# A change to a kernel

A Trainium2 kernel in raw Bass. Each change is traced through the code before it is run; then its result is given, and at the end why.

## The inputs

From the reference program:

~~~python
D_MODEL = 1024
BATCH = 1
SEQ = 256
DEPTH = 1
HEAD_DIM = 64
SB_HEADS = 8
SB_WIDTH = SB_HEADS * HEAD_DIM
RG_BLOCKS = 4
RG_BLOCK_DIM = 64
RG_WIDTH = RG_BLOCKS * RG_BLOCK_DIM
CA_HEADS = 4
CA_WIDTH = CA_HEADS * HEAD_DIM
D_MIX = SB_WIDTH + RG_WIDTH + CA_WIDTH
D_IN = 3 * SB_WIDTH + 2 * RG_WIDTH + CA_WIDTH
IN_SPLITS = (SB_WIDTH, 2 * SB_WIDTH, 3 * SB_WIDTH, 3 * SB_WIDTH + RG_WIDTH, 3 * SB_WIDTH + 2 * RG_WIDTH)
MEM_LEN = 256
CONV_WIDTH = 4
LRU_C = 8.0
SB_BLOCK = 128
N_EXPERTS = 64
TOP_K = 8
N_GROUPS = 8
TOPK_GROUPS = 4
D_EXPERT = 256
D_SHARED = 256
ROUTED_SCALE = 2.5
RMS_EPS = 1e-6
kernel_name = 'hybrid_stickbreak_rglru_memxattn_moe'
_drawn_inputs = setup_inputs
def setup_inputs(seed: int = 0) -> dict:
    key = jax.random.key(seed)
    ks = jax.random.split(key, 28)
    f = jnp.float32
    L = DEPTH
    def nrm(k, shape, fan_in):
        return jax.random.normal(k, shape, f) * fan_in ** -0.5
    def gain(k, shape):
        return 1.0 + 0.02 * jax.random.normal(k, shape, f)
    def small(k, shape):
        return 0.02 * jax.random.normal(k, shape, f)
    u = jax.random.uniform(ks[11], (L, RG_WIDTH), f, 0.9, 0.999)
    a0 = u ** (1.0 / LRU_C)
    lru_lambda = jnp.log(a0) - jnp.log1p(-a0)
    return {
        'x': jax.random.normal(ks[0], (BATCH, SEQ, D_MODEL), f),
        'mem': jax.random.normal(ks[1], (BATCH, MEM_LEN, D_MODEL), f),
        'norm_mix_g': gain(ks[2], (L, D_MODEL)),
        'norm_mem_g': gain(ks[3], (L, D_MODEL)),
        'w_in': nrm(ks[4], (L, D_MODEL, D_IN), D_MODEL),
        'conv_w': nrm(ks[5], (L, CONV_WIDTH, RG_WIDTH), CONV_WIDTH),
        'conv_b': small(ks[6], (L, RG_WIDTH)),
        'w_rgate': nrm(ks[7], (L, RG_BLOCKS, RG_BLOCK_DIM, RG_BLOCK_DIM), RG_BLOCK_DIM),
        'b_rgate': small(ks[8], (L, RG_WIDTH)),
        'w_igate': nrm(ks[9], (L, RG_BLOCKS, RG_BLOCK_DIM, RG_BLOCK_DIM), RG_BLOCK_DIM),
        'b_igate': small(ks[10], (L, RG_WIDTH)),
        'lru_lambda': lru_lambda,
        'w_mem_kv': nrm(ks[12], (L, D_MODEL, 2 * CA_WIDTH), D_MODEL),
        'q_norm_g': gain(ks[13], (L, HEAD_DIM)),
        'k_norm_g': gain(ks[14], (L, HEAD_DIM)),
        'g_out_sb': gain(ks[15], (L, SB_WIDTH)),
        'g_out_rg': gain(ks[16], (L, RG_WIDTH)),
        'g_out_ca': gain(ks[17], (L, CA_WIDTH)),
        'w_out': nrm(ks[18], (L, D_MIX, D_MODEL), D_MIX),
        'norm_ffn_g': gain(ks[19], (L, D_MODEL)),
        'w_router': nrm(ks[20], (L, D_MODEL, N_EXPERTS), D_MODEL),
        'router_bias': 0.01 * jax.random.normal(ks[21], (L, N_EXPERTS), f),
        'w_gate_e': nrm(ks[22], (L, N_EXPERTS, D_MODEL, D_EXPERT), D_MODEL),
        'w_up_e': nrm(ks[23], (L, N_EXPERTS, D_MODEL, D_EXPERT), D_MODEL),
        'w_down_e': nrm(ks[24], (L, N_EXPERTS, D_EXPERT, D_MODEL), D_EXPERT),
        'w_gate_sh': nrm(ks[25], (L, D_MODEL, D_SHARED), D_MODEL),
        'w_up_sh': nrm(ks[26], (L, D_MODEL, D_SHARED), D_MODEL),
        'w_down_sh': nrm(ks[27], (L, D_SHARED, D_MODEL), D_SHARED),
    }
def setup_inputs(seed=0):
    import zlib
    import numpy as np
    out = dict(_drawn_inputs(seed))
    spreads = {}
    factors = {'b_rgate': 3.591, 'b_igate': 2.779}
    for name, (base, spread) in spreads.items():
        noise = np.random.default_rng([zlib.crc32(name.encode()), seed]).standard_normal(out[name].shape)
        drawn = base * np.exp(spread * noise) if base else spread * noise
        out[name] = __import__('jax').numpy.asarray(drawn.astype(out[name].dtype))
    for name, factor in factors.items():
        out[name] = (out[name] * factor).astype(out[name].dtype)
    return out
~~~

## The kernel

This version passes the check below. Parts that the changes do not touch are left out, as marked.

~~~python
import concourse.bass as bass
from concourse import mybir
from contextlib import ExitStack
def hybrid_decoder_layer(
    nc: bass.Bass,
    x, mem, norm_mix_g, norm_mem_g, w_in, conv_w, conv_b, w_rgate, b_rgate, w_igate, b_igate, lru_lambda,
    w_mem_kv, q_norm_g, k_norm_g, g_out_sb, g_out_rg, g_out_ca, w_out, norm_ffn_g, w_router, router_bias,
    w_gate_e, w_up_e, w_down_e, w_gate_sh, w_up_sh, w_down_sh, out,
):
    F32, F32R, BF16, I32 = mybir.dt.float32, mybir.dt.float32r, mybir.dt.bfloat16, mybir.dt.int32
    ALU = mybir.AluOpType
    ACT = mybir.ActivationFunctionType
    AX = mybir.AxisListType
    P = 128
    _, SEQ, D = x.shape
    NT = SEQ // P
    KD = D // P
    HD = 64
    SB, RG, CA = 512, 256, 256
    SB_HEADS, CA_HEADS = SB // HD, CA // HD
    NE, GROUPS, DE = w_router.shape[2], 8, w_gate_e.shape[3]
    EG = NE // GROUPS
    KH = DE // P
    SLOTS = 64
    PAIRS = NE // 2
# ... lines 26 to 28 left out
    RING = 4
    WARM_UP = 8
    KB = 1024
    base = (nc.sbuf_base + 31) // 32 * 32
# ... lines 33 to 37 left out
    def at(name, offset, shape, dt=F32):
# ... lines 39 to 49 left out
    ring_gu = [at(f"ring_gu{s}", o_ring + 24 * KB * s, [P, 2, KD, DE]) for s in range(RING)]
    ring_d = [at(f"ring_d{s}", o_ring + 24 * KB * s + 16 * KB, [P, KH, D]) for s in range(RING)]
# ... lines 52 to 85 left out
    yhi = at("yhi", o_R + 16 * KB, [P, D], F32R)
    ylo = at("ylo", o_R + 20 * KB, [P, D], F32R)
# ... lines 88 to 97 left out
    pick = [at(f"pick{b}", o_V + 4 * KB * b, [P, NT, 8 * SLOTS], F32R) for b in range(2)]
# ... lines 99 to 110 left out
    ov_xg = at("ov_xg", o_O + 8 * KB, [P, KD, P])
    g_ffn = at("g_ffn", o_O + 12 * KB + 2080 + 2 * KB, [P, D])
    rt = Space(o_O + 8 * KB)
# ... lines 114 to 118 left out
    rt = Space(o_O + 12 * KB)
    score = rt("score", [P, NT, NE])
    choice = rt("choice", [P, NT, NE])
    rt = Space(o_O + 12 * KB + 2080 + 6 * KB)
    cand = rt("cand", [P, NT, NE])
    repl = rt("repl", [P, NT, NE])
    gatew = rt("gatew", [P, NT, NE])
    rt = Space(o_O + 12 * KB + 2080 + 8 * KB)
    e_h = rt("e_h", [P, KH, P])
    e_sg = rt("e_sg", [P, DE])
# ... lines 129 to 136 stand in the diff
    ones_b = r("ones_b", [P, P], BF16)
    vecs = r("vecs", [42, P])
    vec = r("vec", [P, 42])
    zeros = r("zeros", [P, SEQ])
    iota1 = r("iota1", [P, SEQ + SLOTS])
    wg_r = r("wg_r", [P, 2, HD])
# ... lines 143 to 149 stand in the diff
    lam = r("lam", [P, 8, 2])
    mx = r("mx", [P, 2, 4])
# ... lines 152 to 159 stand in the diff
        ps = ctx.enter_context(nc.psum_tensor("ps", [P, 8, 512], F32))
        U, T, Y, ACC = 0, 1, (2, 3), (4, 5, 6, 7)
        (
            x_loaded, mem_loaded, vec_loaded, wg_loaded, wV_loaded, kv_loaded, wo_loaded, x1_loaded,
            gffn_loaded, rt_loaded, rb_loaded, consts, zeroed, ssq_act, std_act, xn_dve, vec_ps, vec_dve,
# ... lines 165 to 176 stand in the diff
            rt_loaded rb_loaded consts zeroed ssq_act std_act xn_dve vec_ps vec_dve xT_ps xT_act xT_dve
# ... lines 178 to 188 stand in the diff
        wR_loaded = [ctx.enter_context(nc.semaphore(f"wR_loaded{g}")) for g in range(3)]
        gu_loaded = [ctx.enter_context(nc.semaphore(f"gu_loaded{i}")) for i in range(RING)]
        d_loaded = [ctx.enter_context(nc.semaphore(f"d_loaded{i}")) for i in range(RING)]
        block = ctx.enter_context(nc.Block())
        owner = ["act" if n % 2 == 0 else "dve" for n in range(18)]
# ... lines 194 to 214 left out
        def slot(j):
            return (j + 1) % RING
        def fills(it, j):
            return 4 * it + (j + 1) // RING + 1
# ... lines 219 to 223 left out
        def _(sp):
            def cols(c, n):
                return w_in[0][:, c:c + n].rearrange("(k p) n -> p k n", p=P)
            sp.dma_start(x_in[:], x[0].rearrange("(t p) d -> p t d", p=P)).then_inc(x_loaded, 16)
# ... lines 228 to 230 left out
            for v, n in ((norm_mix_g[0], 8), (norm_mem_g[0], 8), (g_out_sb[0], 4), (g_out_rg[0], 2), (g_out_ca[0], 2),
                         (conv_w[0].rearrange("t c -> (t c)"), 8), (conv_b[0], 2), (b_rgate[0], 2), (b_igate[0], 2),
                         (lru_lambda[0], 2)):
                sp.dma_start(vecs[at_row:at_row + n, :], rows(v, n)).then_inc(vec_loaded, 16)
                at_row += n
            for i, v in enumerate((q_norm_g[0], k_norm_g[0])):
                for half in range(2):
                    sp.dma_start(vecs[QN + i:QN + i + 1, half * HD:(half + 1) * HD], rows(v, 1)).then_inc(vec_loaded, 16)
            for g in range(4):
                sp.dma_start(wA[g][:], cols(256 * g, 256)).then_inc(wA_loaded[g], 16)
            sp.dma_start(mem_in[:], mem[0].rearrange("(t p) d -> p t d", p=P)).then_inc(mem_loaded, 16)
            sp.dma_start(wV[:], cols(2 * SB, SB)).then_inc(wV_loaded, 16)
            for g in (2, 0, 1):
                if g == 0:
                    sp.dma_start(w_kv[:], w_mem_kv[0].rearrange("(k p) n -> p k n", p=P)).then_inc(kv_loaded, 16)
                sp.dma_start(wR[g][:], cols(3 * SB + 256 * g, 256)).then_inc(wR_loaded[g], 16)
            sp.wait_ge(unit_ps, 10)
            load_expert(sp, 1, w_gate_e[0, 0], w_up_e[0, 0], w_down_e[0, 0])
            sp.wait_ge(unit_ps, 14)
            sp.dma_start(wo[:], w_out[0].rearrange("(k p) n -> p k n", p=P)).then_inc(wo_loaded, 16)
            sp.wait_ge(o_ps, SB_HEADS)
            load_expert(sp, 0, w_gate_sh[0], w_up_sh[0], w_down_sh[0])
            sp.wait_ge(unit_ps, 20)
            for e in (1, 2):
# ... lines 255 to 266 stand in the diff
                        n = slot(2 * half + side)
                        sp.dma_start(ring_gu[n][:, 0], w_gate_e[0, bass.ds(e, 1)].rearrange("o (p k) n -> p (o k) n", k=KD)).then_inc(gu_loaded[n], 16)
                        sp.dma_start(ring_gu[n][:, 1], w_up_e[0, bass.ds(e, 1)].rearrange("o (p k) n -> p (o k) n", k=KD)).then_inc(gu_loaded[n], 16)
                    sp.wait_ge(y_ps, 2 * p + 2)
# ... lines 271 to 276 stand in the diff
                    sp.wait_ge(out_dve, 2 * t + half + 1)
                    c = slice(half * 512, (half + 1) * 512)
                    sp.dma_start(out[0, t * P:(t + 1) * P, c], x1[:, t, c]).then_inc(stored, 16)
            sp.wait_ge(stored, 16 * 2 * NT)
        @block.gpsimd
        def _(pool):
            chain = [0]
            def link(ins):
                chain[0] += 1
                ins.then_inc(pool_chain, 1)
                pool.wait_ge(pool_chain, chain[0])
            def diagonal(t, value_off, cmp, lo, n):
                return pool.affine_select(out=t, in_=t, compare_op=cmp, fill=value_off, base=lo, pattern=[[-1, n]],
                                          channel_multiplier=1)
            pool.memset(stat[:, 14:15], 0.0).then_inc(consts, 1)
            link(pool.memset(ident[:], 0.0))
            link(pool.memset(zeros[:], 0.0))
            link(pool.memset(ones[:], 1.0))
# ... lines 295 to 301 stand in the diff
            link(pool.iota(iota1[:], pattern=[[1, SEQ + SLOTS]], base=1, channel_multiplier=0,
                           allow_small_or_imprecise_dtypes=True))
            pool.memset(grp[:], HUGE).then_inc(consts, 1)
            pool.wait_ge(memT_ps, 4)
            for b in range(2):
# ... lines 307 to 309 left out
            pool.memset(stat[:, 15:16], 0.0).then_inc(zeroed, 1)
            for kind, h in walk:
# ... lines 312 to 314 left out
                for t, off in ((keep[h % 2], 1.0), (beta[h % 2], 0.0)):
                    for c in (0, 2):
                        last = pool.affine_select(out=t[:, c * P:(c + 1) * P], in_=t[:, c * P:(c + 1) * P],
                                                  compare_op=ALU.is_gt, fill=off, base=0, pattern=[[-1, P]],
                                                  channel_multiplier=1)
# ... lines 320 to 327 left out
            pool.tensor_tensor(y_sq[:, 0, :], y_sq[:, 0, :], y_sq[:, 1, :], ALU.add).then_inc(ysum_pool, 1)
# ... lines 329 to 338 left out
        def _(act):
            chain = [0]
            def link(ins):
                chain[0] += 1
                ins.then_inc(act_chain, 1)
                act.wait_ge(act_chain, chain[0])
# ... lines 345 to 369 left out
            def evac(n):
# ... lines 371 to 385 left out
                else:
                    dst, bias = (rg_r, BR) if n == 20 else (rg_i, BI)
# ... lines 388 to 467 left out
            act.wait_ge(rg_dve, 1)
# ... lines 469 to 484 left out
            for t in range(NT):
                act.wait_ge(rt_ps, t + 1)
                nc.scalar.activation(score[:, t, :], ps[:, 4 + t, 0:NE], ACT.Sigmoid).then_inc(score_act, 1)
                act.wait_ge(s_gu_ps, t + 1)
                nc.scalar.activation(s_sg[:, t, :], ps[:, 6 + t, 0:DE], ACT.Silu).then_inc(s_sg_act, 1)
            for t in range(NT):
                nc.scalar.copy(xhi[:, t], xn2[:, t]).then_inc(split_act, 1)
# ... lines 492 to 520 stand in the diff
                    act.wait_ge(pt_ps, p + 2)
                    nc.scalar.copy(S[j % 2][:], ps[:, T, 0:SEQ]).then_inc(S_act, 1)
                    act.wait_ge(gslot_dve, 2 * p + 2)
                    for half in range(2):
                        act.wait_ge(y_ps, 2 * p + half + 1)
                        nc.scalar.mul(yhi[:, half * 512:(half + 1) * 512], ps[:, Y[half], :],
# ... lines 527 to 536 stand in the diff
            def link(ins):
                chain[0] += 1
                ins.then_inc(dve_chain, 1)
                dve.wait_ge(dve_chain, chain[0])
            def mean_eps(col, n_ssq):
                dve.wait_ge(ssq_act, n_ssq)
                nc.vector.tensor_scalar(stat[:, col + 2:col + 4], stat[:, col:col + 2], 1.0 / D, EPS, ALU.mult,
                                        ALU.add).then_inc(xn_dve, 1)
# ... lines 545 to 578 left out
            def evac(n):
                dve.wait_ge(unit_ps, n + 1)
                b = ps[:, n % 4, :]
                if n < 8:
                    dst, src = qk[:, n, :], b[:, 0:SEQ]
                elif n < 10:
                    dst, src = v_sb[:, n - 8, :], b
                elif n < 12:
                    dst, src = ca_raw[:, 0, n - 10, :], b[:, 0:CA]
                elif n < 14:
                    link(nc.vector.tensor_copy(v_ca[:, n - 12, :], b[:, CA:2 * CA]))
                    dst, src = ca_raw[:, 1, n - 12, :], b[:, 0:CA]
                elif n < 16:
                    dst, src = xpad[:, n - 14, 3:3 + SEQ], b[:, 0:SEQ]
                elif n < 18:
                    dst, src = gate[:, n - 16, :], b[:, 0:SEQ]
# ... lines 595 to 794 left out
            def shared_hidden(t):
                dve.wait_ge(s_sg_act, t + 1)
                nc.vector.tensor_tensor(s_h[:, t].rearrange("q k p -> q p k"), s_sg[:, t, :].rearrange("q (p k) -> q p k", k=KH),
                                        ps[:, 6 + t, DE:2 * DE].rearrange("q (p k) -> q p k", k=KH), ALU.mult).then_inc(s_h_dve, 1)
# ... lines 799 to 807 left out
            def shared_evac(t):
                dve.wait_ge(s_hT_ps, t + 1)
                nc.vector.tensor_copy(s_hT[:, :, t * P:(t + 1) * P],
                                      ps[:, t, 0:KH * P].rearrange("p (k q) -> p k q", k=KH)).then_inc(s_hT_dve, 1)
# ... lines 812 to 816 left out
            dve.wait_ge(count_ps, 1)
            link(nc.vector.scalar_tensor_tensor(posm[:], ps[:, 3, 0:NT * NE].rearrange("p (t e) -> p t e", t=NT), 1.0,
                                                repl[:], ALU.add, ALU.mult))
            def build_pick(o, buf):
                for t in range(NT):
                    nc.vector.tensor_tensor(
                        pick[buf][:, t, :].rearrange("p (e s) -> p e s", s=SLOTS),
                        iota1[:, 0:SLOTS].unsqueeze(1).to_broadcast([P, 8, SLOTS]),
                        posm[:, t, bass.ds(8 * o, 8)].unsqueeze(2).to_broadcast([P, 8, SLOTS]),
# ... lines 826 to 837 stand in the diff
            link(nc.vector.tensor_tensor(gatew[:], repl[:], score[:], ALU.mult))
            link(nc.vector.reduce_sum(stat[:, 4:6], gatew[:], AX.X))
            link(nc.vector.tensor_scalar(stat[:, 4:6], stat[:, 4:6], 1e-20, None, ALU.add))
# ... lines 841 to 892 stand in the diff
            def octets(it, gather_last):
                for j in range(8):
                    p, o, q, ob = 8 * it + j, 2 * it + j // 4, j % 4, j // 4
                    more = ob == 0 or gather_last
                    if q == 0 and more:
                        dve.wait_ge(pt_ps, p + 1)
# ... lines 899 to 905 stand in the diff
                    dve.wait_ge(hT_ps, p + 1)
                    hidden_T(hTs_dve)
                    dve.wait_ge(S_act, p + 2)
                    slot_gates(gslot[:, j % 2:j % 2 + 1], gslot_dve)
                    dve.wait_ge(gslot_dve, 2 * p + 2)
                    for half in range(2):
                        dve.wait_ge(yhi_act, 2 * p + half + 2)
                        c = slice(half * 512, (half + 1) * 512)
                        nc.vector.scalar_tensor_tensor(ylo[:, c], ps[:, Y[half], :], gslot[:, j % 2:j % 2 + 1],
# ... lines 915 to 926 stand in the diff
        def _(pe):
            mm = nc.tensor.matmul
            pe.wait_ge(consts, 2)
            for _ in range(WARM_UP):
                mm(ps[:, 0, 0:SEQ], ident[:], zeros[:], start=True, stop=True)
            pe.wait_ge(vec_loaded, 16 * 14)
            nc.tensor.transpose(ps[:, 3, 0:42], vecs[:], ident[0:42, 0:42]).then_inc(vec_ps, 1)
            def transposes(src, b0, sem):
                for k in range(KD):
# ... lines 936 to 938 left out
                    if k % 2:
                        last.then_inc(sem, 1)
            pe.wait_ge(xn_dve, 3)
            transposes(lambda t, k: xn[:, t, k * P:(k + 1) * P], 4, xT_ps)
            def unit(n):
# ... lines 944 to 983 left out
                elif n < 22:
# ... lines 985 to 987 left out
                    for c in range(2):
                        for half in range(2):
                            rws = slice(half * HD, (half + 1) * HD)
                            last = mm(b[rws, c * SEQ:(c + 1) * SEQ], w[rws, c, :], xc[rws, c, :], start=True, stop=True)
                elif n < 26:
                    h = n - 22
                    rws = slice(h % 2 * HD, (h % 2 + 1) * HD)
# ... lines 995 to 1012 left out
            for kind, n in walk:
# ... lines 1014 to 1018 left out
                elif kind == "z":
# ... lines 1020 to 1026 left out
                    rws = slice(n % 2 * HD, (n % 2 + 1) * HD)
# ... lines 1028 to 1130 left out
            pe.wait_ge(gu_loaded[0], 32)
# ... lines 1132 to 1139 left out
            pe.wait_ge(route_dve, 2)
# ... lines 1141 to 1145 left out
            mm(pb[:, 2 * NE:3 * NE], ones_b[:], picked[:, 1, :], start=False, stop=True).then_inc(count_ps, 1)
            pe.wait_ge(d_loaded[0], 16)
            pe.wait_ge(score_act, 2)
# ... lines 1149 to 1151 left out
            shared_down(1, 0)
            shared_down(1, 1).then_inc(s_down_ps, 1)
            def gather_chunk(k, buf, bank):
                for i, (part, t) in enumerate(((xhi, 0), (xhi, 1), (xlo, 0), (xlo, 1))):
                    last = mm(ps[:, bank, :], part[:, t, k, :], pick[buf][:, t, :], start=i == 0, stop=i == 3)
# ... lines 1157 to 1163 stand in the diff
                gather_chunk(k, 0, Y[k % 2])
            def gate_up(rows_a, rows_b, na, nb, sem, gathered=None):
                for k in range(KD):
                    if gathered is not None:
                        pe.wait_ge(xg_act if k % 2 == 0 else xg_dve, gathered + (k // 2 + 1))
                    for side, (lhs, n) in enumerate(((rows_a, na), (rows_b, nb))):
                        last = mm(ps[side * SLOTS:(side + 1) * SLOTS, U, :], lhs(k), ring_gu[n][:, :, k, :],
                                  start=k == 0, stop=k == KD - 1)
                last.then_inc(sem, 2)
            def hidden_T(h, sem):
                for kk in range(KH):
                    last = nc.tensor.transpose(ps[:, U, kk * P:(kk + 1) * P], h[:, kk, :], ident[:])
                last.then_inc(sem, 1)
            def slots_T(picks, gate_cols, sem):
                for t in range(NT):
                    nc.tensor.transpose(ps[:, T, t * P:(t + 1) * P], picks(t).bitcast(F32), ident[:])
                for t in range(NT):
                    last = mm(ps[:, T, SEQ:SEQ + 4], picks(t), gate_cols(t), start=t == 0, stop=t == NT - 1)
                last.then_inc(sem, 1)
            def down(na, nb, sem):
                for half in range(2):
                    for kk in range(KH):
                        for side, n in enumerate((na, nb)):
                            last = mm(ps[side * SLOTS:(side + 1) * SLOTS, Y[half], :],
                                      e_hT[:, kk, side * SLOTS:(side + 1) * SLOTS],
                                      ring_d[n][:, kk, half * 512:(half + 1) * 512], start=kk == 0, stop=kk == KH - 1)
                    last.then_inc(sem, 1)
            def scatter(to_token, hi, lo, sem=None, final=False):
                for t in range(NT):
                    for half in range(2):
                        for i, y in enumerate((hi, lo)):
                            last = mm(ps[:, ACC[2 * t + half], :], to_token[:, t * P:(t + 1) * P],
                                      y[:, half * 512:(half + 1) * 512], start=False, stop=final and i == 1,
                                      skip_group_check=True)
                        if final:
# ... lines 1199 to 1227 stand in the diff
                    na, nb = slot(2 * j), slot(2 * j + 1)
                    more = ob == 0 or gather_last
                    pe.wait_ge(gu_loaded[na], 32 * fills(it, 2 * j))
                    pe.wait_ge(gu_loaded[nb], 32 * fills(it, 2 * j + 1))
                    pe.wait_ge(hTs_dve, p + 1)
                    c = 2 * q * SLOTS
                    gate_up(lambda k: xg[ob][:, k, c:c + SLOTS], lambda k: xg[ob][:, k, c + SLOTS:c + 2 * SLOTS],
                            na, nb, gu_ps, 4 * o if q == 0 else None)
# ... lines 1236 to 1252 stand in the diff
                        gather_chunk(2 * q, 1 - ob, Y[0])
                        gather_chunk(2 * q + 1, 1 - ob, Y[1])
                    pe.wait_ge(h_dve, p + 1)
# ... lines 1256 to 1262 stand in the diff
                    if more:
                        pe.wait_ge(xg_act, 4 * (o + 1) + q + 1)
# ... lines 1265 to 1279 stand in the diff
def kernel(**inputs):
    import numpy as _np
    import concourse.bacc as _bacc
    from concourse import mybir as _mybir
    from concourse.bass_utils import run_bass_kernel_spmd as _run
# ... lines 1285 to 1294 left out
~~~

## The check

Each version is built for the chip and then run in the instruction-level simulator with its race detector on. The run must end, and the outputs must be finite and agree with the reference within bounds. A version can fail by a data race, a semaphore race, a deadlock, NaN or inf, wrong values, a read of memory that it has not written, or a refusal by the build. The simulator fills memory that was never written with NaN and refuses most reads of bytes that still belong to an earlier tile. The race detector takes semaphore waits and drains, with what follows from them, as order. Queue order serves between TensorE's matmuls and transposes, except in the row-tile case below; on another engine it does not order a compute instruction's write after an earlier compute instruction's read, whatever the distance. It also counts as data races, when nothing orders them, two engines on one PSUM bank and 32-partition quadrant, reads included; two matmuls from different row tiles of one tiling mode into one bank and quadrant; and two Pool instructions in which different Q7 cores both read or both write the same 16 partitions, the cores being counted from each operand's start partition. A wait on an engine's compute instruction covers its earlier compute instructions. Most reads of SBUF or PSUM bytes last written under another tensor's name are refused, padding included.

## Change 1, to the kernel above

~~~diff
--- before.py
+++ after.py
@@ -129,8 +129,6 @@
     e_hT = rt("e_hT", [P, KH, P])
     S = [rt(f"S{b}", [P, SEQ], F32R) for b in range(2)]
     ov_pick = rt("ov_pick", [P, NT, P], F32R)
-    ov_S = rt("ov_S", [P, SEQ], F32R)
-    ov_h = rt("ov_h", [P, KH, P])
     ident = r("ident", [P, P])
     ones = r("ones", [P, P])
     upper = r("upper", [P, P], BF16)
@@ -143,7 +141,8 @@
     wg_i = r("wg_i", [P, 2, HD])
     picked = r("picked", [P, NT, NE], BF16)
     posm = r("posm", [P, NT, NE])
-    gates2 = r("gates2", [P, NT, PAIRS, 4], F32R)
+    gates2 = r("gates2", [P, NT, NE, 2], F32R)
+    pair_gates = gates2[:].rearrange("p t (n two) h -> p t n (two h)", two=2)
     stat = r("stat", [P, 16])
     gslot = r("gslot", [P, 2])
     ov_gslot = r("ov_gslot", [P, 1])
@@ -152,8 +151,14 @@
     ca_rs = r("ca_rs", [P, 2, NT, CA_HEADS])
     g_rs = r("g_rs", [P, 3, NT])
     grp = r("grp", [P, NT, 16])
-    cnt_row = r("cnt_row", [1, 4, NE + 1])
-    cum = r("cum", [1, NE + 1], I32)
+    row = r("row", [P, 1])
+    cnt = r("cnt", [P, NE])
+    blk = r("blk", [P, NE])
+    end = r("end", [P, NE])
+    before = r("before", [P, NE])
+    item = r("item", [P, 4])
+    n_extra = r("n_extra", [P, 1], I32)
+    extra = r("extra", [1, 2 * P], I32)
     assert r.offset <= nc.sbuf_usable_end, r.offset - nc.sbuf_usable_end
     MIX, MEM, GOUT, CW, CB, BR, BI, LAM, QN, KN = 0, 8, 16, 24, 32, 34, 36, 38, 40, 41
     with ExitStack() as ctx:
@@ -165,12 +170,12 @@
             xT_ps, xT_act, xT_dve, memT_ps, memT_act, memT_dve, unit_ps, unit_act, unit_dve, conv_dve, z_ps,
             bc_act, mask_pool, w_dve, wT_ps, wT_act, o_ps, yT_dve, lam_act, lam_dve, gelu_dve, gelu_act,
             rg_act, camax_dve, cap_dve, oca_ps, oca_dve, yrg_dve, ysq_act, wo_ps, x1_dve, x2T_ps, x2T_act,
-            x2T_dve, split_act, split_dve, rt_ps, score_act, route_dve, count_ps, cum_dve, s_gu_ps,
+            x2T_dve, split_act, split_dve, rt_ps, score_act, route_dve, count_ps, cnt_dve, s_gu_ps,
             s_sg_act, s_h_dve, s_hT_ps, s_hT_dve, s_down_ps, pick_dve, gather_ps, xg_act, xg_dve, gu_ps,
             sg_act, h_dve, hT_ps, hTs_dve, pt_ps, S_act, gslot_dve, y_ps, yhi_act, ylo_dve,
             ov_pick_dve, ov_gather_ps, ov_xg_act, ov_xg_dve, ov_pt_ps, ov_S_act, ov_gslot_dve, ov_gu_ps,
-            ov_sg_act, ov_h_dve, ov_hT_ps, ov_hTs_dve, ov_y_ps, ov_yhi_act, ov_ylo_dve, ov_scatter_ps,
-            last_ps, out_dve, stored, act_chain, dve_chain, pool_chain, rg_dve, ca_ss_dve, ca_rt_act,
+            ov_sg_act, ov_h_dve, ov_hT_ps, ov_hTs_dve, ov_y_ps, ov_yhi_act, ov_ylo_dve, item_dve,
+            item_ps, extra_dve, last_ps, out_dve, stored, act_chain, dve_chain, pool_chain, rg_dve, ca_ss_dve, ca_rt_act,
             ca_rs_dve, gates_dve, ahi_act, alo_dve, whi_act, wlo_dve, yg_act, ysum_pool, g_rt_act,
         ) = [ctx.enter_context(nc.semaphore(name)) for name in """
             x_loaded mem_loaded vec_loaded wg_loaded wV_loaded kv_loaded wo_loaded x1_loaded gffn_loaded
@@ -178,11 +183,11 @@
             memT_ps memT_act memT_dve unit_ps unit_act unit_dve conv_dve z_ps bc_act mask_pool w_dve
             wT_ps wT_act o_ps yT_dve lam_act lam_dve gelu_dve gelu_act rg_act camax_dve cap_dve oca_ps
             oca_dve yrg_dve ysq_act wo_ps x1_dve x2T_ps x2T_act x2T_dve split_act split_dve rt_ps
-            score_act route_dve count_ps cum_dve s_gu_ps s_sg_act s_h_dve s_hT_ps s_hT_dve s_down_ps
+            score_act route_dve count_ps cnt_dve s_gu_ps s_sg_act s_h_dve s_hT_ps s_hT_dve s_down_ps
             pick_dve gather_ps xg_act xg_dve gu_ps sg_act h_dve hT_ps hTs_dve pt_ps S_act gslot_dve y_ps
             yhi_act ylo_dve ov_pick_dve ov_gather_ps ov_xg_act ov_xg_dve ov_pt_ps ov_S_act
             ov_gslot_dve ov_gu_ps ov_sg_act ov_h_dve ov_hT_ps ov_hTs_dve ov_y_ps ov_yhi_act ov_ylo_dve
-            ov_scatter_ps last_ps out_dve stored act_chain dve_chain pool_chain rg_dve ca_ss_dve
+            item_dve item_ps extra_dve last_ps out_dve stored act_chain dve_chain pool_chain rg_dve ca_ss_dve
             ca_rt_act ca_rs_dve gates_dve ahi_act alo_dve whi_act wlo_dve yg_act ysum_pool g_rt_act
         """.split()]
         wA_loaded = [ctx.enter_context(nc.semaphore(f"wA_loaded{g}")) for g in range(4)]
@@ -255,12 +260,9 @@
                 load_expert(sp, slot(e), w_gate_e[0, e], w_up_e[0, e], w_down_e[0, e])
             sp.wait_ge(s_down_ps, 1)
             load_expert(sp, slot(3), w_gate_e[0, 3], w_up_e[0, 3], w_down_e[0, 3])
-            sp.wait_ge(cum_dve, 1)
             with sp.Fori(0, (NE - 4) // 4) as i:
                 for half in range(2):
                     p = 2 * i + half
-                    done = nc.sync.value_load(cum[0:1, bass.ds(2 * p + 2, 1)], min_val=0, max_val=NE)
-                    sp.wait_ge(ov_gu_ps, 2 * done + 1)
                     sp.wait_ge(gu_ps, 2 * p + 2)
                     for side in range(2):
                         e = 4 * i + 2 * half + side + 4
@@ -271,6 +273,21 @@
                     for side in range(2):
                         e = 4 * i + 2 * half + side + 4
                         n = slot(2 * half + side)
+                        sp.dma_start(ring_d[n][:], w_down_e[0, bass.ds(e, 1)].rearrange("o (p k) n -> p (o k) n", k=KH)).then_inc(d_loaded[n], 16)
+            sp.wait_ge(extra_dve, 1)
+            n_more = nc.sync.value_load(n_extra[0:1, 0:1], min_val=0, max_val=NE // 4)
+            with nc.sync.If(n_more > 0):
+                sp.wait_ge(gu_ps, 2 * PAIRS - 2)
+                with nc.sync.Fori(0, n_more) as i:
+                    sp.wait_ge(ov_gu_ps, 2 * i + 1)
+                    e0 = nc.sync.value_load(extra[0:1, bass.ds(2 * i, 1)], min_val=0, max_val=NE - 1)
+                    e1 = nc.sync.value_load(extra[0:1, bass.ds(2 * i + 1, 1)], min_val=0, max_val=NE - 1)
+                    for n, e in ((slot(0), e0), (slot(1), e1)):
+                        sp.dma_start(ring_gu[n][:, 0], w_gate_e[0, bass.ds(e, 1)].rearrange("o (p k) n -> p (o k) n", k=KD)).then_inc(gu_loaded[n], 16)
+                        sp.dma_start(ring_gu[n][:, 1], w_up_e[0, bass.ds(e, 1)].rearrange("o (p k) n -> p (o k) n", k=KD)).then_inc(gu_loaded[n], 16)
+                    sp.wait_ge(y_ps, 2 * PAIRS - 2)
+                    sp.wait_ge(ov_y_ps, 2 * i + 1)
+                    for n, e in ((slot(0), e0), (slot(1), e1)):
                         sp.dma_start(ring_d[n][:], w_down_e[0, bass.ds(e, 1)].rearrange("o (p k) n -> p (o k) n", k=KH)).then_inc(d_loaded[n], 16)
             for t in range(NT):
                 for half in range(2):
@@ -295,7 +312,8 @@
             diagonal(ident[:], 1.0, ALU.not_equal, 0, P).then_inc(consts, 1)
             link(pool.memset(ones_b[:], 1.0))
             link(pool.memset(xpad[:, :, 0:3], 0.0))
-            link(pool.memset(cnt_row[:], 0.0))
+            link(pool.memset(before[:], 0.0))
+            link(pool.iota(row[:], pattern=[[0, 1]], base=0, channel_multiplier=1, allow_small_or_imprecise_dtypes=True))
             link(pool.memset(upper[:], 1.0))
             link(pool.affine_select(out=upper[:], in_=upper[:], compare_op=ALU.is_gt, fill=0.0, base=0,
                                     pattern=[[1, P]], channel_multiplier=-1))
@@ -492,29 +510,23 @@
             for i in range(KD // 2):
                 act.wait_ge(gather_ps, 2 * i + 1)
                 nc.scalar.copy(xg[0][:, 2 * i, :], ps[:, Y[0], :]).then_inc(xg_act, 1)
-            def overflow(p):
-                lo = nc.scalar.value_load(cum[0:1, bass.ds(2 * p, 1)], min_val=0, max_val=NE)
-                hi = nc.scalar.value_load(cum[0:1, bass.ds(2 * p + 2, 1)], min_val=0, max_val=NE)
-                with nc.scalar.If(hi > lo):
-                    with nc.scalar.Fori(lo, hi) as j:
-                        act.wait_ge(ov_gather_ps, 2 * j + 1)
-                        nc.scalar.copy(ov_xg[:, 0:4, :], ps[:, Y[0], :].rearrange("p (a b) -> p a b", a=4)).then_inc(ov_xg_act, 1)
-                        act.wait_ge(ov_pt_ps, j + 1)
-                        nc.scalar.copy(ov_S[:], ps[:, T, 0:SEQ]).then_inc(ov_S_act, 1)
-                        act.wait_ge(ov_gu_ps, 2 * j + 3)
-                        act.wait_ge(h_dve, p + 1)
-                        nc.scalar.activation(e_sg[:], ps[:, U, 0:DE], ACT.Silu).then_inc(ov_sg_act, 1)
-                        act.wait_ge(ov_gslot_dve, 2 * j + 2)
-                        for half in range(2):
-                            act.wait_ge(ov_y_ps, 2 * j + half + 1)
-                            nc.scalar.mul(yhi[:, half * 512:(half + 1) * 512], ps[:, Y[half], :],
-                                          ov_gslot[:]).then_inc(ov_yhi_act, 1)
+            def extra_pair(i):
+                act.wait_ge(ov_gather_ps, 2 * i + 1)
+                nc.scalar.copy(ov_xg[:, 0:4, :], ps[:, Y[0], :].rearrange("p (a b) -> p a b", a=4)).then_inc(ov_xg_act, 1)
+                act.wait_ge(ov_pt_ps, i + 1)
+                nc.scalar.copy(S[0][:], ps[:, T, 0:SEQ]).then_inc(ov_S_act, 1)
+                act.wait_ge(ov_gu_ps, 2 * i + 3)
+                nc.scalar.activation(e_sg[:], ps[:, U, 0:DE], ACT.Silu).then_inc(ov_sg_act, 1)
+                act.wait_ge(ov_gslot_dve, 2 * i + 2)
+                for half in range(2):
+                    act.wait_ge(ov_y_ps, 2 * i + half + 2)
+                    nc.scalar.mul(yhi[:, half * 512:(half + 1) * 512], ps[:, Y[half], :],
+                                  ov_gslot[:]).then_inc(ov_yhi_act, 1)
             def octets(it, gather_last):
                 for j in range(8):
                     p, o, q, ob = 8 * it + j, 2 * it + j // 4, j % 4, j // 4
                     act.wait_ge(gu_ps, 2 * p + 2)
                     nc.scalar.activation(e_sg[:], ps[:, U, 0:DE], ACT.Silu).then_inc(sg_act, 1)
-                    overflow(p)
                     if ob == 0 or gather_last:
                         act.wait_ge(gather_ps, 8 * (o + 1) + 2 * q + 1)
                         nc.scalar.copy(xg[1 - ob][:, 2 * q, :], ps[:, Y[0], :]).then_inc(xg_act, 1)
@@ -527,10 +539,14 @@
                                       gslot[:, j % 2:j % 2 + 1]).then_inc(yhi_act, 1)
             act.sem_inc(S_act, 1)
             act.sem_inc(yhi_act, 1)
-            act.wait_ge(cum_dve, 1)
             with act.Fori(0, PAIRS // 8 - 1) as it:
                 octets(it, True)
             octets(PAIRS // 8 - 1, False)
+            act.wait_ge(extra_dve, 1)
+            n_more = nc.scalar.value_load(n_extra[0:1, 0:1], min_val=0, max_val=NE // 4)
+            with nc.scalar.If(n_more > 0):
+                with nc.scalar.Fori(0, n_more) as i:
+                    extra_pair(i)
         @block.vector
         def _(dve):
             chain = [0]
@@ -826,12 +842,7 @@
                         ALU.is_equal).then_inc(pick_dve, 1)
             shared_evac(1)
             build_pick(0, 0)
-            cr = cnt_row
-            link(nc.vector.tensor_scalar(cr[:, 1, 0:NE], ps[0:1, 3, 2 * NE:3 * NE], float(SLOTS), None, ALU.is_gt))
-            link(nc.vector.tensor_scalar(cr[:, 2, 0:NE], ps[0:1, 3, 2 * NE:3 * NE], float(SLOTS + P), None, ALU.is_gt))
-            link(nc.vector.tensor_tensor(cr[:, 1, 0:NE], cr[:, 1, 0:NE], cr[:, 2, 0:NE], ALU.add))
-            link(nc.vector.tensor_tensor_scan(cr[:, 0, 1:NE + 1], cr[:, 1, 0:NE], cr[:, 3, 0:NE], 0.0, ALU.add, ALU.add))
-            nc.vector.tensor_copy(cum[:], cr[:, 0, :]).then_inc(cum_dve, 1)
+            nc.vector.tensor_copy(cnt[:], ps[:, 3, 2 * NE:3 * NE]).then_inc(cnt_dve, 1)
             for t in range(NT):
                 dve.wait_ge(split_act, t + 1)
                 nc.vector.tensor_tensor(xlo[:, t], xn2[:, t], xhi[:, t].bitcast(F32), ALU.subtract).then_inc(split_dve, 1)
@@ -841,52 +852,61 @@
             link(nc.vector.reciprocal(stat[:, 4:6], stat[:, 4:6]))
             for t in range(NT):
                 link(nc.vector.tensor_scalar(gatew[:, t, :], gatew[:, t, :], stat[:, 4 + t:5 + t], 2.5, ALU.mult, ALU.mult))
-            g4 = gatew[:].rearrange("p t (n two) -> p t n two", two=2)
-            link(nc.vector.tensor_copy(gates2[:, :, :, 0:2], g4))
-            nc.vector.tensor_tensor(gates2[:, :, :, 2:4], g4, gates2[:, :, :, 0:2].bitcast(F32),
+            g1 = gatew[:].unsqueeze(3)
+            link(nc.vector.tensor_copy(gates2[:, :, :, 0:1], g1))
+            nc.vector.tensor_tensor(gates2[:, :, :, 1:2], g1, gates2[:, :, :, 0:1].bitcast(F32),
                                     ALU.subtract).then_inc(gates_dve, 1)
             for i in range(KD // 2):
                 dve.wait_ge(gather_ps, 2 * i + 2)
                 nc.vector.tensor_copy(xg[0][:, 2 * i + 1, :], ps[:, Y[1], :]).then_inc(xg_dve, 1)
-            dve.wait_ge(cum_dve, 1)
-            def slot_gates(dst, sem, sides=(0, 1)):
-                for part, side in enumerate(sides):
-                    rws = slice(part * SLOTS, (part + 1) * SLOTS)
-                    nc.vector.reduce_sum(dst[rws], ps[rws, T, SEQ + side:SEQ + side + 3:2], AX.X).then_inc(sem, 1)
+            def list_extra():
+                dve.wait_ge(cnt_dve, 1)
+                link(nc.vector.tensor_scalar(blk[:], cnt[:], float(SLOTS), None, ALU.is_gt))
+                for more in (2, 3):
+                    link(nc.vector.scalar_tensor_tensor(blk[:], cnt[:], float(more * SLOTS), blk[:], ALU.is_gt, ALU.add))
+                link(nc.vector.tensor_tensor_scan(end[:], blk[:], before[:], 0.0, ALU.add, ALU.add))
+                link(nc.vector.tensor_scalar(before[:], end[:], row[:], None, ALU.is_le))
+                link(nc.vector.reduce_sum(item[:, 0:1], before[:], AX.X))
+                link(nc.vector.tensor_tensor(blk[:], blk[:], before[:], ALU.mult))
+                link(nc.vector.reduce_sum(item[:, 1:2], blk[:], AX.X))
+                link(nc.vector.tensor_scalar(item[:, 2:3], item[:, 0:1], float(NE), float(SEQ), ALU.is_ge, ALU.mult))
+                link(nc.vector.tensor_tensor(item[:, 1:2], row[:], item[:, 1:2], ALU.subtract))
+                link(nc.vector.tensor_scalar(item[:, 1:2], item[:, 1:2], float(SLOTS), float(SLOTS), ALU.mult, ALU.add))
+                link(nc.vector.tensor_scalar(item[:, 1:2], item[:, 1:2], float(SEQ), item[:, 2:3], ALU.min, ALU.max))
+                link(nc.vector.tensor_scalar(item[:, 0:1], item[:, 0:1], float(NE - 1), None, ALU.min))
+                nc.vector.tensor_copy(item[:, 3:4], item[:, 1:2]).then_inc(item_dve, 1)
+                link(nc.vector.tensor_scalar(end[:, 0:1], end[:, NE - 1:NE], 0.5, 0.25, ALU.mult, ALU.add))
+                link(nc.vector.tensor_scalar(end[:, 0:1], end[:, 0:1], 8388608.0, None, ALU.add))
+                link(nc.vector.tensor_scalar(end[:, 0:1], end[:, 0:1], -8388608.0, None, ALU.add))
+                link(nc.vector.tensor_copy(n_extra[:], end[:, 0:1]))
+            def slot_gates(dst, sem):
+                for side in range(2):
+                    rws = slice(side * SLOTS, (side + 1) * SLOTS)
+                    nc.vector.reduce_sum(dst[rws], ps[rws, T, SEQ + 2 * side:SEQ + 2 * side + 2], AX.X).then_inc(sem, 1)
             def hidden(dst, sem):
                 nc.vector.tensor_tensor(dst[:].rearrange("q k p -> q p k"), e_sg[:].rearrange("q (p k) -> q p k", k=KH),
                                         ps[:, U, DE:2 * DE].rearrange("q (p k) -> q p k", k=KH), ALU.mult).then_inc(sem, 1)
             def hidden_T(sem):
                 nc.vector.tensor_copy(e_hT[:], ps[:, U, 0:2 * P].rearrange("p (k t) -> p k t", k=KH)).then_inc(sem, 1)
-            def overflow(p):
-                c0 = nc.vector.value_load(cum[0:1, bass.ds(2 * p, 1)], min_val=0, max_val=NE)
-                c2 = nc.vector.value_load(cum[0:1, bass.ds(2 * p + 2, 1)], min_val=0, max_val=NE)
-                with nc.vector.If(c2 > c0):
-                    c1 = nc.vector.value_load(cum[0:1, bass.ds(2 * p + 1, 1)], min_val=0, max_val=NE)
-                    for side, lo, hi in ((0, c0, c1), (1, c1, c2)):
-                        with nc.vector.If(hi > lo):
-                            with nc.vector.Fori(lo, hi) as j:
-                                overflow_item(2 * p + side, side, j, j - lo)
-            def overflow_item(e, side, j, c):
-                dve.wait_ge(ov_scatter_ps, j + 1)
-                first = nc.s_assert_within(
-                    c * P + SLOTS, SLOTS, SLOTS + P,
-                    skip_runtime_bounds_check_because="an expert has at most 256 tokens, so at most two items")
-                for t in range(NT):
-                    nc.vector.tensor_tensor(ov_pick[:, t, :], iota1[:, bass.ds(first, P)],
-                                            posm[:, t, bass.ds(e, 1)].to_broadcast([P, P]),
-                                            ALU.is_equal).then_inc(ov_pick_dve, 1)
-                dve.wait_ge(ov_gather_ps, 2 * j + 2)
+            def extra_pair(i):
+                for side in range(2):
+                    e = nc.vector.value_load(extra[0:1, bass.ds(2 * i + side, 1)], min_val=0, max_val=NE - 1)
+                    first = nc.vector.value_load(extra[0:1, bass.ds(2 * i + (P + side), 1)], min_val=SLOTS, max_val=SEQ)
+                    for t in range(NT):
+                        nc.vector.tensor_tensor(ov_pick[:, t, side * SLOTS:(side + 1) * SLOTS], iota1[:, bass.ds(first, SLOTS)],
+                                                posm[:, t, bass.ds(e, 1)].to_broadcast([P, SLOTS]),
+                                                ALU.is_equal).then_inc(ov_pick_dve, 1)
+                dve.wait_ge(ov_gather_ps, 2 * i + 2)
                 nc.vector.tensor_copy(ov_xg[:, 4:8, :], ps[:, Y[1], :].rearrange("p (a b) -> p a b", a=4)).then_inc(ov_xg_dve, 1)
-                dve.wait_ge(ov_S_act, j + 1)
-                slot_gates(ov_gslot[:], ov_gslot_dve, (side, side))
-                dve.wait_ge(ov_sg_act, j + 1)
-                hidden(ov_h, ov_h_dve)
-                dve.wait_ge(ov_hT_ps, j + 1)
+                dve.wait_ge(ov_S_act, i + 1)
+                slot_gates(ov_gslot[:], ov_gslot_dve)
+                dve.wait_ge(ov_sg_act, i + 1)
+                hidden(e_h, ov_h_dve)
+                dve.wait_ge(ov_hT_ps, i + 1)
                 hidden_T(ov_hTs_dve)
-                dve.wait_ge(ov_gslot_dve, 2 * j + 2)
+                dve.wait_ge(ov_gslot_dve, 2 * i + 2)
                 for half in range(2):
-                    dve.wait_ge(ov_yhi_act, 2 * j + half + 1)
+                    dve.wait_ge(ov_yhi_act, 2 * i + half + 1)
                     c = slice(half * 512, (half + 1) * 512)
                     nc.vector.scalar_tensor_tensor(ylo[:, c], ps[:, Y[half], :], ov_gslot[:], yhi[:, c].bitcast(F32),
                                                    ALU.mult, ALU.subtract).then_inc(ov_ylo_dve, 1)
@@ -899,7 +919,6 @@
                         build_pick(o + 1, 1 - ob)
                     dve.wait_ge(sg_act, p + 1)
                     hidden(e_h, h_dve)
-                    overflow(p)
                     if more:
                         dve.wait_ge(gather_ps, 8 * (o + 1) + 2 * q + 2)
                         nc.vector.tensor_copy(xg[1 - ob][:, 2 * q + 1, :], ps[:, Y[1], :]).then_inc(xg_dve, 1)
@@ -915,12 +934,20 @@
                                                        yhi[:, c].bitcast(F32), ALU.mult, ALU.subtract).then_inc(ylo_dve, 1)
             dve.sem_inc(hTs_dve, 1)
             dve.sem_inc(ylo_dve, 1)
+            list_extra()
             with dve.Fori(0, PAIRS // 8 - 1) as it:
                 octets(it, True)
+            dve.wait_ge(item_ps, 1)
+            nc.vector.tensor_copy(extra[:], ps[0:1, T, 0:2 * P]).then_inc(extra_dve, 1)
             octets(PAIRS // 8 - 1, False)
+            dve.wait_ge(extra_dve, 1)
+            n_more = nc.vector.value_load(n_extra[0:1, 0:1], min_val=0, max_val=NE // 4)
+            with nc.vector.If(n_more > 0):
+                with nc.vector.Fori(0, n_more) as i:
+                    extra_pair(i)
             for t in range(NT):
                 for half in range(2):
-                    dve.wait_ge(last_ps, 2 * t + half + 1)
+                    dve.wait_ge(last_ps, 4 * n_more + (2 * t + half + 1))
                     c = slice(half * 512, (half + 1) * 512)
                     nc.vector.tensor_tensor(x1[:, t, c], x1[:, t, c], ps[:, ACC[2 * t + half], :], ALU.add).then_inc(out_dve, 1)
         @block.tensor
@@ -1157,7 +1184,7 @@
                 last.then_inc(gather_ps, 1)
             pe.wait_ge(split_dve, 2)
             pe.wait_ge(pick_dve, 2)
-            pe.wait_ge(cum_dve, 1)
+            pe.wait_ge(cnt_dve, 1)
             for k in range(KD):
                 if k >= 2:
                     pe.wait_ge(xg_act if k % 2 == 0 else xg_dve, k // 2)
@@ -1199,29 +1226,38 @@
                             last.then_inc(sem, 1)
                 if sem is not None and not final:
                     last.then_inc(sem, 1)
-            def overflow_item(p, j, n, d_fill):
-                pe.wait_ge(ov_pick_dve, 2 * j + 2)
-                pe.wait_ge(gates_dve, 1)
+            def extra_pair(i):
+                na, nb = slot(0), slot(1)
+                pe.wait_ge(ov_pick_dve, 4 * i + 4)
                 for k in range(KD):
                     for t in range(NT):
                         last = mm(ps[:, Y[k // 4], k % 4 * P:(k % 4 + 1) * P], xn2[:, t, k, :],
                                   ov_pick[:, t, :].bitcast(F32), start=t == 0, stop=t == NT - 1)
                     if k % 4 == 3:
                         last.then_inc(ov_gather_ps, 1)
-                slots_T(lambda t: ov_pick[:, t, :], lambda t: gates2[:, t, bass.ds(p, 1), :], ov_pt_ps)
-                pe.wait_ge(h_dve, p + 1)
-                pe.wait_ge(ov_xg_act, j + 1)
-                pe.wait_ge(ov_xg_dve, j + 1)
-                gate_up(lambda k: ov_xg[:, k, 0:SLOTS], lambda k: ov_xg[:, k, SLOTS:P], n, n, ov_gu_ps)
-                pe.wait_ge(ov_h_dve, j + 1)
-                hidden_T(ov_h, ov_hT_ps)
-                pe.wait_ge(d_loaded[n], d_fill)
-                pe.wait_ge(ov_hTs_dve, j + 1)
-                down(n, n, ov_y_ps)
-                pe.wait_ge(ov_yhi_act, 2 * j + 2)
-                pe.wait_ge(ov_ylo_dve, 2 * j + 2)
-                pe.wait_ge(ov_S_act, j + 1)
-                scatter(ov_S, yhi, ylo, ov_scatter_ps)
+                for t in range(NT):
+                    nc.tensor.transpose(ps[:, T, t * P:(t + 1) * P], ov_pick[:, t, :].bitcast(F32), ident[:])
+                for side in range(2):
+                    e = nc.tensor.value_load(extra[0:1, bass.ds(2 * i + side, 1)], min_val=0, max_val=NE - 1)
+                    for t in range(NT):
+                        last = mm(ps[:, T, SEQ + 2 * side:SEQ + 2 * side + 2], ov_pick[:, t, :],
+                                  gates2[:, t, bass.ds(e, 1), :], start=t == 0, stop=t == NT - 1)
+                last.then_inc(ov_pt_ps, 1)
+                pe.wait_ge(gu_loaded[na], 32 * (i + fills(PAIRS // 8, 0)))
+                pe.wait_ge(gu_loaded[nb], 32 * (i + fills(PAIRS // 8, 1)))
+                pe.wait_ge(ov_xg_act, i + 1)
+                pe.wait_ge(ov_xg_dve, i + 1)
+                gate_up(lambda k: ov_xg[:, k, 0:SLOTS], lambda k: ov_xg[:, k, SLOTS:P], na, nb, ov_gu_ps)
+                pe.wait_ge(ov_h_dve, i + 1)
+                hidden_T(e_h, ov_hT_ps)
+                pe.wait_ge(d_loaded[na], 16 * (i + fills(PAIRS // 8, 0)))
+                pe.wait_ge(d_loaded[nb], 16 * (i + fills(PAIRS // 8, 1)))
+                pe.wait_ge(ov_hTs_dve, i + 1)
+                down(na, nb, ov_y_ps)
+                pe.wait_ge(ov_yhi_act, 2 * i + 2)
+                pe.wait_ge(ov_ylo_dve, 2 * i + 2)
+                pe.wait_ge(ov_S_act, i + 1)
+                scatter(S[0], yhi, ylo, last_ps, final=True)
             def octets(it, gather_last):
                 for j in range(8):
                     p, o, q, ob = 8 * it + j, 2 * it + j // 4, j % 4, j // 4
@@ -1236,17 +1272,6 @@
                     pe.wait_ge(yhi_act, 2 * p + 1)
                     pe.wait_ge(ylo_dve, 2 * p + 1)
                     pe.wait_ge(S_act, p + 1)
-                    if j == 0:
-                        pe.wait_ge(zeroed, 2)
-                    scatter(S[(j + 1) % 2], yhi, ylo)
-                    c0 = nc.tensor.value_load(cum[0:1, bass.ds(2 * p, 1)], min_val=0, max_val=NE)
-                    c2 = nc.tensor.value_load(cum[0:1, bass.ds(2 * p + 2, 1)], min_val=0, max_val=NE)
-                    with nc.tensor.If(c2 > c0):
-                        c1 = nc.tensor.value_load(cum[0:1, bass.ds(2 * p + 1, 1)], min_val=0, max_val=NE)
-                        for side, (lo, hi) in enumerate(((c0, c1), (c1, c2))):
-                            with nc.tensor.If(hi > lo):
-                                with nc.tensor.Fori(lo, hi) as item:
-                                    overflow_item(p, item, (na, nb)[side], 16 * fills(it, 2 * j + side))
                     if more:
                         if q == 0:
                             pe.wait_ge(pick_dve, 2 * (o + 2))
@@ -1256,7 +1281,10 @@
                     hidden_T(e_h, hT_ps)
                     if j == 0:
                         pe.wait_ge(gates_dve, 1)
-                    slots_T(lambda t: pick[ob][:, t, c:c + 2 * SLOTS], lambda t: gates2[:, t, bass.ds(p, 1), :], pt_ps)
+                    slots_T(lambda t: pick[ob][:, t, c:c + 2 * SLOTS], lambda t: pair_gates[:, t, bass.ds(p, 1), :], pt_ps)
+                    if j == 0:
+                        pe.wait_ge(zeroed, 2)
+                    scatter(S[(j + 1) % 2], yhi, ylo)
                     pe.wait_ge(d_loaded[na], 16 * fills(it, 2 * j))
                     pe.wait_ge(d_loaded[nb], 16 * fills(it, 2 * j + 1))
                     pe.wait_ge(hTs_dve, p + 2)
@@ -1265,15 +1293,26 @@
                         pe.wait_ge(xg_dve, 4 * (o + 1) + q + 1)
                     down(na, nb, y_ps)
             pe.sem_inc(pt_ps, 1)
-            pe.sem_inc(ov_scatter_ps, 1)
             pe.sem_inc(ov_gu_ps, 1)
+            pe.sem_inc(ov_y_ps, 1)
             with pe.Fori(0, PAIRS // 8 - 1) as it:
                 octets(it, True)
+            pe.wait_ge(item_dve, 1)
+            pe.wait_ge(S_act, PAIRS - 7)
+            pe.wait_ge(gslot_dve, 2 * (PAIRS - 8))
+            for i in range(2):
+                last = mm(ps[0:1, T, i * P:(i + 1) * P], item[:, i:i + 1], ident[:], start=True, stop=True)
+            last.then_inc(item_ps, 1)
+            pe.wait_ge(extra_dve, 1)
             octets(PAIRS // 8 - 1, False)
             pe.wait_ge(yhi_act, 2 * PAIRS + 1)
             pe.wait_ge(ylo_dve, 2 * PAIRS + 1)
             pe.wait_ge(S_act, PAIRS + 1)
             scatter(S[(PAIRS + 1) % 2], yhi, ylo, last_ps, final=True)
+            n_more = nc.tensor.value_load(n_extra[0:1, 0:1], min_val=0, max_val=NE // 4)
+            with nc.tensor.If(n_more > 0):
+                with nc.tensor.Fori(0, n_more) as i:
+                    extra_pair(i)
 _INS = ['x', 'mem', 'norm_mix_g', 'norm_mem_g', 'w_in', 'conv_w', 'conv_b', 'w_rgate', 'b_rgate', 'w_igate', 'b_igate',
         'lru_lambda', 'w_mem_kv', 'q_norm_g', 'k_norm_g', 'g_out_sb', 'g_out_rg', 'g_out_ca', 'w_out', 'norm_ffn_g',
         'w_router', 'router_bias', 'w_gate_e', 'w_up_e', 'w_down_e', 'w_gate_sh', 'w_up_sh', 'w_down_sh']
~~~

### Trace

1. The hunks in order.
 - Tensors: `ov_S` and `ov_h` go. `gates2` becomes [P, NT, NE, 2], with the view `pair_gates`. `cnt_row` and `cum` give way to `row`, `cnt`, `blk`, `end`, `before`, `item`, `n_extra`, `extra`.
 - Semaphores: `cum_dve` becomes `cnt_dve`; `ov_scatter_ps` goes; `item_dve`, `item_ps`, `extra_dve` come.
 - SP: the overflow wait leaves the refill loop; a tail loop refills ring slots 1 and 2.
 - Pool: `before` is zeroed, `row` is an iota.
 - ACT: `overflow` becomes `extra_pair`, run after all octets, with `S[0]` and `e_sg`.
 - DVE: `cnt` copy, new gate layout, `list_extra`, `extra_pair`, `extra` copy, `last_ps` target.
 - PE: `extra_pair`, later scatter in the octet, two item matmuls in bank T.

2. Names. The tuple and the string both read `ov_ylo_dve, item_dve, item_ps, extra_dve, last_ps`, and `cnt_dve` stands in one place in both. No printed use of `cum` or `ov_scatter_ps` remains. Space: the new `r` tensors take 4 + 4*256 + 16 + 4 + 1024 = 2072 bytes; the old two took 1040 + 260 = 1300. Growth is under 1 KiB and the full total cannot be formed from the printed lines.

3. First writers. `cnt` copies `ps[:, 3, 2 * NE:3 * NE]` on 128 partitions; the matmul `mm(pb[:, 2 * NE:3 * NE], ones_b[:], ...)` fills all of them, each with the same counts. `before` and `row` are written on Pool ahead of `iota1`, which `build_pick` reads earlier on DVE; the DVE wait on `consts` is in left-out lines, but a wait that covers `iota1` covers both. PE reuses bank 3 after `pe.wait_ge(cnt_dve, 1)`, the last DVE read of it.

4. Is the list right? `blk` is (c>64)+(c>128)+(c>192). The scan gives inclusive sums in `end`. `before` is 1 where `end[e] <= row`, so its sum is the expert of item `row`, and the sum of `blk*before` is the items ahead. Take counts e3=70, e9=140: `end` is 1 from e3, 3 from e9. Row 0: 3 experts before, item 3, first 64. Row 1: e9, index 0, first 64. Row 2: index 1, first 128. Row 3: 64 before, `item2`=256, so first becomes max(min(..,256),256)=256 and expert 63. `iota1[256:320]` holds 257..320, which no position matches, so the filler picks nothing. The slice ends at 320 = SEQ+SLOTS, in bounds. Correct.

5. `n_extra`: total 0 gives 0.25, 1 gives 0.75, 2 gives 1.25, 3 gives 1.75. Adding 2^23 in its own fp32 instruction rounds to 0, 1, 1, 2. The bound of 16: k items of one expert need at least 64k+1 assignments, so 2048 assignments allow at most 31 items (as with 31 experts of 65), so 16 pairs; `extra` is indexed to 31 and 128+31 of 256. Each dependent DVE step is linked; the one unlinked copy to `item[:, 3:4]` is followed by writes to `end` only.

6. Bank T handover. After octets 0..23, `S_act` is 1+24=25 = `PAIRS - 7`, and `gslot_dve` is 48 = `2 * (PAIRS - 8)`. Both readers of T are thus done before PE writes `ps[0:1, T, 0:256]`. The second matmul has `start=True`; by the Trainium skill's PSUM page this clears bits, not data, so the first half survives. DVE waits `item_ps`, copies, increments `extra_dve`, and PE waits for that before reusing T. Could it cycle? DVE's trip 23 needs only PE work of trip 23, already issued; `item_dve` was raised before the loop. No cycle. fp32 by identity carries small integers.

7. Gates. `gates2[..., 0:1]` is the rounded gate and `1:2` the remainder, with a link between. The pair view gives e0 hi, e0 lo, e1 hi, e1 lo, and `slot_gates` sums `SEQ + 2*side : +2` on that side's 64 rows. In `extra_pair` each side's matmul writes its two columns. The same four columns, consistent.

8. Ring counts. `fills(4, 0)` = 16+0+1 = 17 and `fills(4, 1)` = 17. Slots 1 and 2 had experts 0,4..60 and 1,5..61: 16 fills. The extras are fill 17+i. SP waits `gu_ps` 62, which is pair 30 (experts 60, 61, slots 1 and 2), and `y_ps` 62 for the down weights. For i=0, `ov_gu_ps` and `ov_y_ps` start at 1 and SP wants 1; for i=1, 3 after one pair. ACT wants `ov_gu_ps` 2i+3 and `ov_y_ps` 2i+half+2: 3, 2, 3 at i=0, right with the seed of 1. Can trip 0's PE increments meet SP's first waits early? They need SP's own DMA first.

9. The moved scatter. At trip p it reads `S[(j + 1) % 2]`, `yhi`, `ylo` after `hidden_T` and `slots_T`. ACT's S copy for p goes to `S[j % 2]`, the other buffer; its previous reader, the scatter of p-1, precedes `pt_ps` of p on PE. New `yhi` and `ylo` wait for `y_ps`, raised by `down` after the scatter. `slots_T` still follows the waits on `S_act` p+1 and `ylo_dve` 2p+1, so T is free. `zeroed` is now waited after `slots_T`; what it zeroes is partly in left-out lines, yet scatter at p=0 reads only `S[1]`, `yhi`, `ylo` as seeds. If `S[0]` were zeroed too, ACT's first copy would lose an order; no printed line shows that.

10. Extra pair, banks. Gather into Y (2, 3) at i=0 follows `yhi_act` 65 and `ylo_dve` 65; at i=1 it follows `ov_yhi_act` 2 and `ov_ylo_dve` 2. T: `S_act` 33, and `gslot` of p=31 lies before `ylo`. U: `gate_up` follows the `hTs_dve` 33 wait ahead of the last `down`; later trips follow `ov_hTs_dve`. `down` writes Y after both `ov_xg` waits. ACT and DVE read different Y banks for `ov_xg`, then T in turn through `ov_S_act`, U through `ov_sg_act`, Y through `ov_yhi_act`. No bank meets two engines.

11. Extra pair, SBUF reuse. The removed `act.wait_ge(h_dve, p + 1)` guarded `e_sg`; now `ov_gu_ps` comes from matmuls behind PE's own wait on `h_dve` 32, then on `ov_h_dve`. `e_h` is rewritten after `ov_sg_act`, which follows PE's earlier transposes. `S[0]` was last read by the scatter in trip 31; ACT writes it after `ov_pt_ps`. The final scatter reads `S[33 % 2]` = `S[1]`, untouched.
 `ov_pick` at i+1 is rewritten on DVE after `ov_S_act` i+1, behind PE's last read. `ov_gslot` is read by DVE's own `ylo` and written next trip: the write waits `ov_S_act`, which follows PE's wait on `ov_ylo_dve`, so it does not lean on queue order. `ov_xg` is rewritten behind `ov_gather_ps`, which follows `gate_up` of the trip before.

12. Accumulators. The scatter after pair 31 sets `stop`, and the extras go on with `start=False`; the PSUM page says `last_mm` has no effect on the bits, so they add. `last_ps` gains 4 per final scatter: total 4+4n, and DVE waits 4n+1..4n+4, the last scatter's four. With n=0 it is 1..4.

13. Legality. Two column halves of 64 in one bank are column tiles, not row tiles. `item[:, i:i+1]` is a one-column stationary operand and output `ps[0:1]` starts at partition 0. The `extra` copy goes PSUM to SBUF as int32 on DVE. The float32r matmul of 2 columns is new where 4 stood; the Trainium skill does not give a lower limit.

14. Forecast. Counts, banks and reuse all close on printed lines. The riskiest new access is the item matmul into bank T between octets, closed by `pe.wait_ge(S_act, PAIRS - 7)`, `pe.wait_ge(gslot_dve, 2 * (PAIRS - 8))` and the later `pe.wait_ge(extra_dve, 1)`. What remains is small: the unseen `zeroed` lines, the space total and the narrow float32r matmul. A pass is expected.

Verdict before the run: it passes the check (chance of passing: 80 in 100).

### Result

The version passed the check. It also gave the right result on a Trainium2 chip.

## Why change 1 passed

A near version deadlocked:

~~~text
DeadlockException: Deadlock detected!
simulate(): machine quiescent with 8 timeline(s) still parked — deadlock:
  The program has branches, so an instruction said to be still to come may never run.
  Core 0: PE is stuck at I-3972 (EventSemaphore, just before kernel.py:1197): gu_loaded1 (Sem224) is 544 and must be >= 2080. Everything found on this core that adds to it has run; SP I-336 (DMACopy, kernel.py:287) is the last in program order.
  Core 0: SP is stuck at I-352 (DMACopy, kernel.py:296): out_dve (Sem199) is 0 and must be >= 1. DVE I-2014 (TensorTensor, kernel.py:952) would add 1, but comes 9 instructions after I-1997, where DVE is stuck; 3 more instructions would add to it.
[cut]
~~~

From that version to this one:

~~~diff
--- before.py
+++ after.py
@@ -1244,6 +1244,6 @@
                                   gates2[:, t, bass.ds(e, 1), :], start=t == 0, stop=t == NT - 1)
                 last.then_inc(ov_pt_ps, 1)
-                pe.wait_ge(gu_loaded[na], 32 * (i + fills(PAIRS // 2, 0)))
-                pe.wait_ge(gu_loaded[nb], 32 * (i + fills(PAIRS // 2, 1)))
+                pe.wait_ge(gu_loaded[na], 32 * (i + fills(PAIRS // 8, 0)))
+                pe.wait_ge(gu_loaded[nb], 32 * (i + fills(PAIRS // 8, 1)))
                 pe.wait_ge(ov_xg_act, i + 1)
                 pe.wait_ge(ov_xg_dve, i + 1)
@@ -1251,6 +1251,6 @@
                 pe.wait_ge(ov_h_dve, i + 1)
                 hidden_T(e_h, ov_hT_ps)
-                pe.wait_ge(d_loaded[na], 16 * (i + fills(PAIRS // 2, 0)))
-                pe.wait_ge(d_loaded[nb], 16 * (i + fills(PAIRS // 2, 1)))
+                pe.wait_ge(d_loaded[na], 16 * (i + fills(PAIRS // 8, 0)))
+                pe.wait_ge(d_loaded[nb], 16 * (i + fills(PAIRS // 8, 1)))
                 pe.wait_ge(ov_hTs_dve, i + 1)
                 down(na, nb, ov_y_ps)
~~~

One place where this change breaks is the fill count that an extra pair waits for. SP's tail loop refills the rings of `slot(0)` and `slot(1)`, that is slots 1 and 2. Slot 1 held experts 0, 4 .. 60 and slot 2 held 1, 5 .. 61: 16 fills each, so extra pair i is fill 17+i. `pe.wait_ge(gu_loaded[na], 32 * (i + fills(PAIRS // 8, 0)))` asks for just that: PAIRS // 8 is 4, 4*4+0+1 = 17, 32*17 = 544 at i=0. The down weights wait for 16*17 = 272.

The near version took `PAIRS // 2`, the wrong unit: fills counts four per trip of eight pairs, and a trip number of 16 gives 4*16+0+1 = 65. The message shows both numbers: `gu_loaded1` "is 544 and must be >= 2080", and 32*65 = 2080. The fill that PE needed had landed, and nothing more was to come. SP had left its loop and stood at `out_dve`, which DVE raises only as the last extra pair's scatter raises `last_ps`. The rule is from the code: a wait may not exceed what is ever added.

SP's leaving after fill 17 also shows one extra pair on these inputs, so trips i>=1 were likely not run. The seeds `pe.sem_inc(ov_gu_ps, 1)` and `pe.sem_inc(ov_y_ps, 1)` let SP's first trip run.

The trace in hindsight. Step 8 decided it: it recounted 16 fills per slot and fill 17+i, the very count the near version missed, though the last step ranked bank T as riskier.

One step has false words. Step 5 says the unlinked copy to `item[:, 3:4]` "is followed by writes to `end` only"; `link(nc.vector.tensor_copy(n_extra[:], end[:, 0:1]))` follows too. Nothing there touches `item`, so its conclusion holds. Step 6 also misnames a unit: its "octets 0..23" are pairs 0..23, the three trips of the loop; its counts of 25 and 48 are right.

Step 9 rested on left-out lines for what `zeroed` guards, and step 2 could not form the space total. The pass settles both for the checker, and the build took the 2-column float32r matmul that step 13 left open. The right result on the chip shows no harm there for these inputs.

To carry over. When a tail loop reuses ring slots after a main loop, count the fills each slot has had and compare them with the wait at trip 0, checking the unit of the argument given to the fill-count helper.
